# A change to a kernel

A Trainium2 kernel in raw Bass. Each change is traced through the code before it is run; then its result is given, and at the end why.

## The inputs

From the reference program:

~~~python
D_MODEL = 1024
BATCH = 1
SEQ = 512
DEPTH = 1
GRID_W = 64
CTX_LEN = 256
N_MIX_GROUPS = 4
D_GROUP = D_MODEL // N_MIX_GROUPS
D_MIX = N_MIX_GROUPS * D_GROUP
A_HEADS = 4
A_QK = 32
A_V = D_GROUP // A_HEADS
Q_BLOCK = 128
ROPE_BASE = 10000.0
B_HEADS = 4
B_DIM = D_GROUP // B_HEADS
WIN_R = 8
WIN_C = 16
POOL_SIZES = (2, 4, 8, 16)
POOL_CH = D_GROUP // len(POOL_SIZES)
HY_CH = D_GROUP
HY_ORDER = 2
HY_SHORT = 3
HY_BANDS = 16
HY_EMB = 1 + 2 * HY_BANDS
HY_HIDDEN = 64
HY_SIN_FREQ = 1.0
HY_MIN_DECAY = math.log(1e-2) / 1.5
HY_MAX_DECAY = math.log(1e-2) / 0.3
D_IN = 2 * A_HEADS * 2 * A_QK + A_HEADS * A_V + 3 * B_HEADS * B_DIM + D_GROUP + (HY_ORDER + 1) * HY_CH
N_EXPERTS = 16
N_EXPERT_GROUPS = 4
TOPK_GROUPS = 1
TOP_K = 2
D_EXPERT = 512
EPS = 1e-6
F32 = jnp.float32
ATTN_HEADS = 8
KV_HEADS = 2
Q_PER_KV = ATTN_HEADS // KV_HEADS
HEAD_DIM = 64
D_ATTN = ATTN_HEADS * HEAD_DIM
D_KV = KV_HEADS * HEAD_DIM
WINDOW = 128
BLOCK = 128
NUM_BUCKETS = 32
D_SSM = 512
def setup_inputs(seed=0):
    out = dict(first_inputs(seed))
    for name, value in second_inputs(seed + 1).items():
        if name != "x":
            out[name + "_2"] = value
    return out
def setup_inputs(seed=0):
    import zlib
    import numpy as np
    out = dict(_drawn_inputs(seed))
    spreads = {}
    factors = {'a_lambda': 8.0,
     'b_rpb': 8.0,
     'norm_gain_2': 8.0,
     'b_gate_2': 8.0,
     'attn_sink_2': 8.0,
     'rel_bias_table_2': 3.624,
     'ssm_a_re_2': 64.0,
     'ssm_a_im_2': 47.6,
     'ssm_log_dt_2': 49.744,
     'ssm_b_re_2': 64.0,
     'ssm_b_im_2': 64.0,
     'ssm_c_re_2': 64.0,
     'ssm_c_im_2': 64.0,
     'b_glu_2': 39.57}
    for name, (base, spread) in spreads.items():
        noise = np.random.default_rng([zlib.crc32(name.encode()), seed]).standard_normal(out[name].shape)
        drawn = base * np.exp(spread * noise) if base else spread * noise
        out[name] = jnp.asarray(drawn.astype(out[name].dtype))
    for name, factor in factors.items():
        out[name] = (out[name] * factor).astype(out[name].dtype)
    return out
~~~

## The kernel

This version passes the check below. Parts that the changes do not touch are left out, as marked.

~~~python
from contextlib import ExitStack
import math
import numpy as np
# ... lines 4 to 9 stand in the diff
P = 128
D = 1024
KD = D // P
T = 512
C = 256
TC = T + C
# ... lines 16 to 18 left out
SLAB = 4096
RING = 3
# ... lines 21 to 120 left out
class Units:
    def __init__(self, units):
        self.at, self.released = {}, {}
# ... lines 124 to 127 left out
        for n, (key, engine) in enumerate(units):
# ... lines 129 to 132 left out
    def slot(self, key):
        return self.at[key] % PSLOTS
    def full(self, key):
        return self.at[key] + 1
    def before(self, key):
        n = self.at[key] - PSLOTS
        return self.order[n] if n >= 0 else None
Q_SSM = 4
GP = 16
GQ = GP // Q_SSM
CH = 16
STEP = 8
# ... lines 145 to 151 left out
def ssm_units(i):
    q, r = i // ROUNDS, i % ROUNDS
    out = [("sy", q - 1)] if r == 0 and q else []
    if q < Q_SSM:
        out += {0: [("wt", q, 0)], 1: [("wt", q, 1)], 2: [("kern", q, 0)], 3: [("kern", q, 1)], 4: [("sv", q)]}.get(r, [])
    return out
def enumerate_rounds(n):
    i = 0
    for turn in turns("g", n):
# ... lines 161 to 164 left out
        elif turn == ("s", 1, 0):
            yield 0, None
def units_after_moe():
# ... lines 168 to 174 left out
    u += [(("gate", 0), "act"), (("gate", 1), "act"), (("glu", 0), "act"), (("glu", 1), "act")]
    for m in range(KD):
        u += [(("branch", m), "dve")]
        if m + 2 < KD:
            u += [(("gate", m + 2), "act")]
# ... lines 180 to 192 stand in the diff
        xT = sb("xT", [P, KD, T])
        hT = sb("hT", [P, KD, TC])
        ring = sb("ring", [P, RING, SLAB])
        vec = sb("vec", [P, NVEC])
        row = sb("row", [P, ROW["f_b3"][0]])
# ... lines 198 to 211 left out
        arena = sb("arena", [P, 26640 + 1056 + 512])
        mixT = hT[:, :, 0:T]
        def region(start, shape):
            n = int(np.prod(shape))
            assert start + n <= arena.shape[1], (start, shape)
            names = "abcd"[:len(shape)]
            flat = arena[:, start:start + n]
            if len(shape) == 1:
                return flat
            return flat.rearrange(f"p ({' '.join(names)}) -> p {' '.join(names)}",
                                  **{c: s for c, s in zip(names, shape)})
# ... lines 223 to 292 left out
        at = [0]
        def after(*shape):
            r = region(at[0], list(shape))
            at[0] += int(np.prod(shape))
            return r
        u_T, u_perm = after(4, T), after(4, T)
        z_a, z_s = after(4, T), after(4, T)
        attn_at = at[0]
        q_g, k_g, v_g = after(4, T), after(2, T), after(QT, P)
        g_bias, g_prob = after(2, WIN), after(2, WIN)
        ssm_p, ssm_asc, ssm_pow = after(15, 2 * GP), after(2, STEP + 1, 2 * GP), after(2, 2, GP, STEP + 1)
        ssm_B, ssm_C, ssm_Bb = after(2, 2, GQ, CH), after(2, 2, GQ, CH), after(2, 2 * GQ, CH)
        late_at = at[0]
        ssm_CA = [after(2, 2, GQ, (STEP + 1) * CH) for _ in range(2)]
        ssm_PB = [after(2, 2 * GQ, STEP * CH)]
        ssm_W = after(2, 2 * GQ, P)
        ssm_M = after(2 * GQ, P)
        ssm_K = after(2 * GQ, LAGS * CH)
        ssm_pt = after((STEP + 1) * CH * GQ)
        in_ring = [0]
        def ringed(*shape):
            n = int(np.prod(shape))
            flat = ring[:, 0:2].rearrange("p a b -> p (a b)")[:, in_ring[0]:in_ring[0] + n]
            in_ring[0] += n
            names = "abcd"[:len(shape)]
            return flat.rearrange(f"p ({' '.join(names)}) -> p {' '.join(names)}", **dict(zip(names, shape)))
        ssm_V, ssm_X = ringed(2, 2 * GQ, NCH), ringed(2, 2 * GQ, NCH)
        ssm_E, ssm_t, ssm_D = ringed(2, 2 * GQ, NCH), ringed(2, 2 * GQ, NCH), ringed(2 * GQ, NCH)
        ssm_PB.append(ringed(2, 2 * GQ, STEP * CH))
        ssm_Bb = [ssm_Bb, ringed(2, 2 * GQ, CH)]
# ... lines 323 to 332 stand in the diff
        def R(name):
            a, b = ROW[name]
            return row[:, a:b]
        s_filled = sem("s_filled")
        s_act_read = sem("s_act_read")
        s_dve_read = sem("s_dve_read")
# ... lines 339 to 422 left out
        s_yfull = sem("s_yfull")
        s_gelu = sem("s_gelu")
        s_ssm_out = sem("s_ssm_out")
        s_merged = sem("s_merged")
        s_x3 = sem("s_x3")
# ... lines 428 to 433 stand in the diff
        s_M = sem("s_M")
        s_yscr = sem("s_yscr")
        s_moe_w = [sem(f"s_moe_w{j}") for j in range(3)]
        s_gbias = [sem(f"s_gbias{j}") for j in range(2)]
        def bank(key, half):
            return PS[:, 2 * U.slot(key) + half, :]
# ... lines 440 to 442 left out
        def banks_free(eng, key):
            was = U.before(key)
            if was is not None:
                eng.wait_ge(s_act_read if U.by[was] == "act" else s_dve_read, U.released[was])
        def read(eng, key):
            eng.wait_ge(s_act_read if U.by[key] == "act" else s_dve_read, U.released[key])
        def filled(eng, key):
            eng.wait_ge(s_filled, U.full(key))
        def slab(key):
            n = slab_at[key]
            return ring[:, n % RING, :]
        def slab_here(eng, key):
            n = slab_at[key]
            eng.wait_ge(s_slab[n % RING], 16 * (n // RING + 1))
        last_unit = {**{("ada", j): ("ada", j) for j in range(12)}, ("w_in", 3): ("hy", 0), ("w_in", 4): ("hy", 2), ("w_in", 0): ("ak_ctx",),
                     ("w_in", 1): ("bq",), ("w_in", 2): ("bv", 1), ("w_out", 0): ("wo", 1), ("w_out", 1): ("wo", 3),
                     ("in2", 0): ("q", 1), ("in2", 1): ("u", 0), ("in2", 2): ("za", 0), ("in2", 3): ("zs", 0),
                     ("in2", 4): ("glu", 1), ("mg", 0): ("branch", 3), ("mg", 1): ("branch", 7),
                     **{("g", j): ("gate", 2 * j + 1) for j in range(4)},
                     ("out2", 0): ("o2", 1), ("out2", 1): ("o2", 3)}
        block = ctx.enter_context(nc.Block())
        @block.sync
        def _(sp):
# ... lines 466 to 472 left out
            def load(n):
# ... lines 474 to 477 left out
                sp.dma_start(ring[:, n % RING, :], slabs_d[n]).then_inc(s_slab[n % RING], 16)
            load(0)
            sp.dma_start(arena[:, R_HY:R_HY + 1024], row_d[:, ROW["f_b3"][0]:]).then_inc(s_decay_in, 16)
# ... lines 481 to 485 left out
            sp.dma_start(xT[:], xT_d).then_inc(s_x, 16)
            sp.dma_start(hT[:, :, T:TC], ctxT_d).then_inc(s_x, 16)
# ... lines 488 to 514 left out
            for n in range(3):
                sp.dma_start(ring[:, n], moe_d[n]).then_inc(s_moe_w[n], 16)
# ... lines 517 to 520 left out
            with sp.Fori(1, tiles) as j:
                e = sp.value_load(expert_i[0:1, bass.ds(j, 1)], min_val=0, max_val=EXPERTS - 1)
                sp.wait_ge(s_w1x, j)
                sp.dma_start(ring[:, 0], moe_d[bass.ds(3 * e, 1)].rearrange("a p c -> p (a c)")).then_inc(s_moe_w[0], 16)
                sp.wait_ge(s_w3x, j)
                sp.dma_start(ring[:, 1], moe_d[bass.ds(3 * e + 1, 1)].rearrange("a p c -> p (a c)")).then_inc(s_moe_w[1], 16)
                sp.wait_ge(s_moe_y, j)
                sp.dma_start(ring[:, 2], moe_d[bass.ds(3 * e + 2, 1)].rearrange("a p c -> p (a c)")).then_inc(s_moe_w[2], 16)
# ... lines 529 to 533 left out
            sp.dma_start(u_scr.rearrange("(q p) n -> p q n", p=P), u_perm).then_inc(s_uscr, 16)
# ... lines 535 to 563 left out
            sp.dma_start(u_perm, y_scr.rearrange("(q p) n -> p q n", p=P)).then_inc(s_yback, 16)
            for n in range(N_BEFORE_MOE + 7, len(SLABS)):
                load(n)
            for k in range(KD):
                sp.wait_ge(s_final, k + 1)
                sp.dma_start(out_d[:, k], hT[:, k, 0:T]).then_inc(s_out, 16)
            sp.wait_ge(s_out, 16 * KD)
        @block.gpsimd
        def _(pool):
# ... lines 573 to 588 left out
            W = T + 2 * POOL_PAD
            src, lo, hi = pool_u, 0, W
            for level, half in enumerate((1, 1, 2, 4)):
                dst = pool_s[:, level % 2]
                if level == 0:
                    a, b, lo, hi = src[:, :, lo:hi - 1], src[:, :, lo + 1:hi], lo + 1, hi
                else:
                    a, b, lo, hi = src[:, :, lo:hi - 2 * half], src[:, :, lo + 2 * half:hi], lo + half, hi - half
                nc.gpsimd.tensor_tensor(dst[:, :, lo:hi], a, b, ALU.add).then_inc(s_pool, 1)
# ... lines 598 to 607 left out
                nc.gpsimd.tensor_tensor(pool_d[rows, group, :], pool_d[rows, group, :],
                                        pool_u[rows, group, POOL_PAD:POOL_PAD + T], ALU.subtract).then_inc(s_pool_d, 1)
# ... lines 610 to 623 left out
            def take():
                pool.indirect_dma_start(out=taken, out_offset=None, in_=stream_rows,
                                        in_offset=bass.IndirectOffsetOnAxis(ap=tile_i, axis=0)).then_inc(s_taken, 16)
# ... lines 627 to 629 left out
            with pool.Fori(0, tiles) as j:
                pool.wait_ge(s_taken_tr, j + 1)
                pool.wait_ge(s_taken, 16 * j + 16)
                nc.gpsimd.tensor_copy(tile_i, tokens_i[:, bass.ds(j + 1, 1)]).then_inc(s_tile_i, 1)
                pool.wait_ge(s_tile_i, j + 2)
                pool.sem_inc(s_pool_go, 1)
                take()
            pool.wait_ge(s_rows, 16 * tiles + 16)
            pool.sem_inc(s_pool_go, 1)
# ... lines 639 to 646 left out
            def then(ins):
                did[0] += 1
                ins.then_inc(s_pool2, 1)
                pool.wait_ge(s_pool2, did[0])
            def times(out, x, y, op):
                then(nc.gpsimd.tensor_tensor(out, x, y, op))
            for q in range(Q_SSM):
                pairs = slice(GQ * q, GQ * q + GQ)
# ... lines 655 to 663 left out
                shape = [P, 2, GQ, CH]
# ... lines 665 to 676 left out
                for d in range(2):
                    shape = [P, GQ, STEP, CH]
# ... lines 679 to 689 left out
                    shape = [P, GQ, STEP + 1, CH]
# ... lines 691 to 700 left out
                pool.sem_inc(s_prep, 1)
        @block.scalar
        def _(act):
            steps = [0]
            def then(ins):
                steps[0] += 1
                ins.then_inc(s_act, 1)
                act.wait_ge(s_act, steps[0])
# ... lines 709 to 711 left out
            def ada_copy(j):
# ... lines 713 to 715 left out
                nc.scalar.activation(ada_row, bank(("ada", j), 0)[0:2, :], ACT.Copy).then_inc(s_act_read, 1)
# ... lines 717 to 730 left out
            def spectrum(f):
                filled(act, ("spec", f))
                nc.scalar.activation(spec[:, f].rearrange("p a b -> p (a b)"), both(("spec", f)),
                                     ACT.Copy).then_inc(s_act_read, 1)
# ... lines 735 to 737 left out
            for k in range(KD):
                if k % 4 == 0:
                    spectrum(k // 4)
                nc.scalar.activation(sq[:, k, 0:T], xT[:, k], ACT.Square).then_inc(s_sq, 1)
                nc.scalar.activation(sq[:, k, T:TC], hT[:, k, T:TC], ACT.Square).then_inc(s_sq, 1)
# ... lines 743 to 752 left out
            def copy_unit(key, dst, src, scale=1.0):
                filled(act, key)
                nc.scalar.activation(dst, src, ACT.Copy, scale=scale).then_inc(s_act_read, 1)
# ... lines 756 to 780 left out
            def out_tr(a, qt):
# ... lines 782 to 784 left out
                nc.scalar.activation(mixT[:, first:first + 2, P * qt:P * qt + P],
                                     bank(key, 0)[:, 0:2 * P].rearrange("p (a b) -> p a b", a=2),
                                     ACT.Copy).then_inc(s_act_read, 1)
            n = QT * HEADS
            for a in ("a", "b"):
                base = 0 if a == "a" else 2 * n
                for turn in turns(a, n):
                    key, reader = unit_of(a, turn)
                    i = turn[-1]
                    if turn[0] == "s":
                        _, i, c = turn
# ... lines 796 to 804 left out
                    elif turn[0] == "t":
# ... lines 806 to 810 left out
                        nc.scalar.activation(probT, both(key)[:, 0:TC], ACT.Copy).then_inc(s_act_read, 1)
                    elif turn[0] == "ada":
                        ada_copy(i)
                    elif turn[0] == "ot_a":
                        filled(act, key)
                        nc.scalar.activation(mixT[:, 0:2], both(key).rearrange("p (a b) -> p a b", a=2),
                                             ACT.Copy).then_inc(s_act_read, 1)
# ... lines 818 to 828 left out
            for k in range(KD):
                act.wait_ge(s_x1, k + 1)
                nc.scalar.activation(sq[:, k, 0:T], xT[:, k], ACT.Square).then_inc(s_sq, 1)
# ... lines 832 to 845 left out
            nc.scalar.activation(taken_flat, PS[:, 2:4, :].rearrange("p a b -> p (a b)"), ACT.Copy).then_inc(s_taken_T, 1)
            with act.Fori(0, tiles) as j:
# ... lines 848 to 850 left out
                nc.scalar.activation(taken_flat, PS[:, 2:4, :].rearrange("p a b -> p (a b)"),
                                     ACT.Copy).then_inc(s_taken_T, 1)
                act.wait_ge(s_moe_y, j + 1)
                act.wait_ge(s_rows, 16 * j + 16)
                nc.scalar.activation(y_tile[:, 0:512], PS[:, 6, :], ACT.Copy).then_inc(s_y_act, 1)
                act.wait_ge(s_y_act, j + 1)
                act.wait_ge(s_y_dve, j + 1)
                act.dma_start(y_rows[bass.ds(P * j, P), :], y_tile).then_inc(s_rows, 16)
            for j, key in enumerate((("n3",), ("n4",))):
                for k in range(KD):
                    act.wait_ge(s_x2, KD * j + k + 1)
                    nc.scalar.activation(sq[:, k, 0:T], xT[:, k], ACT.Square).then_inc(s_sq, 1)
# ... lines 863 to 878 left out
            nc.scalar.activation(v_g.rearrange("p a b -> p (a b)"), bank(key, 1), ACT.Copy).then_inc(s_act_read, 1)
# ... lines 880 to 886 left out
            def ssm_step(kind, q, j=None):
# ... lines 888 to 890 left out
                elif kind == "kern":
                    filled(act, key)
                    for g2 in range(2):
                        ins = nc.scalar.activation(
                            ssm_K[0:CH].rearrange("p (a b) c -> p a b c", b=2)[:, 2 * j:2 * j + 2, g2],
                            bank(key, g2)[0:CH, 0:2 * LAGS * CH].rearrange("p (a c) -> p a c", a=2), ACT.Copy)
                    ins.then_inc(s_act_read, 1)
                elif kind == "sv":
# ... lines 899 to 901 left out
                    for r in range(2):
                        src = bank(key, r).rearrange("p (a k) -> p a k", k=NCH)
                        nc.scalar.activation(ssm_V[:, r, 0:GQ], src[:, 0:GQ], ACT.Copy)
                        ins = nc.scalar.activation(ssm_V[:, r, GQ:, ::-1], src[:, GQ:], ACT.Copy)
                    ins.then_inc(s_act_read, 1)
                else:
                    filled(act, key)
                    for g2 in range(2):
                        for a_ in range(2):
                            dst = hT[:, 2 * q + a_, T:TC].rearrange("p (b g k) -> p b g k", b=2, g=2)[:, :, g2]
                            src = bank(key, g2)[:, 2 * NCH * a_:2 * NCH * a_ + 2 * NCH].rearrange("p (b k) -> p b k", b=2)
                            ins = nc.scalar.activation(dst, src, ACT.Copy)
                    ins.then_inc(s_act_read, 1)
            for round_, turn in enumerate_rounds(n):
# ... lines 916 to 919 left out
                key, _ = unit_of("g", turn)
                i = turn[1]
                cols = P * len(window(i % QT))
                if turn[0] == "s":
# ... lines 924 to 929 left out
                    nc.scalar.activation(g_prob[:, i % 2, 0:cols], bank(key, 0)[:, 0:cols], ACT.Exp,
                                         bias=stat[:, i % 8, 0:1], accum_out=stat[:, i % 8, 1:2]).then_inc(s_act_read, 1)
                elif turn[0] == "t":
# ... lines 933 to 935 left out
                    nc.scalar.activation(g_probT.rearrange("p a b -> p (a b)")[:, 0:cols], bank(key, 0)[:, 0:cols],
                                         ACT.Copy).then_inc(s_act_read, 1)
            def gate(m):
                key = ("gate", m)
                filled(act, key)
                if m >= 2:
                    act.wait_ge(s_merged, m - 1)
                for c in range(2):
# ... lines 944 to 950 stand in the diff
                nc.scalar.activation(u_T[:, c], u_T[:, c], ACT.Gelu_apprx_tanh).then_inc(s_gelu, 1)
            for j in range(2):
                key = ("glu", j)
                filled(act, key)
                for c in range(2):
# ... lines 956 to 963 stand in the diff
            root(7, rstd[:, 0:T])
        @block.vector
        def _(dve):
            steps = [0]
            def then(ins):
                steps[0] += 1
                ins.then_inc(s_dve, 1)
                dve.wait_ge(s_dve, steps[0])
            dve.wait_ge(s_small, 48)
            for j in range(2):
# ... lines 974 to 979 left out
                nc.vector.tensor_scalar(arg, bank(key, 0)[0:64, :], V(name)[0:64], None,
                                        ALU.add).then_inc(s_dve_read, 1)
# ... lines 982 to 989 left out
            def ada(j):
# ... lines 991 to 993 left out
                nc.vector.tensor_tensor(mod[:, a:b], bank(key, 0)[:, 0:8].rearrange("p (a b) -> p a b", b=2),
                                        V("ada_b", a, b)[:, :, None].broadcast_to([P, b - a, 2]),
                                        ALU.add).then_inc(s_dve_read, 1)
            ada(0)
            dve.wait_ge(s_decay_in, 32)
            for t in range(QT):
                key = ("f3", t)
                filled(dve, key)
                nc.vector.tensor_tensor(filt[:, t].rearrange("p a b c -> p (a b c)"), both(key),
                                        f_b3.rearrange("p a b c -> p (a b c)"), ALU.add).then_inc(s_dve_read, 1)
                read(dve, key)
                dve.sem_inc(s_filt_raw, 1)
# ... lines 1006 to 1009 left out
            for t in range(QT):
# ... lines 1011 to 1013 left out
                nc.vector.tensor_tensor(even_odd[:, 1, t], filt[:, t, :, 0], filt[:, t, :, 1],
                                        ALU.subtract).then_inc(s_eo, 1)
# ... lines 1016 to 1023 left out
            nc.vector.tensor_scalar(fnorm[:], bank(key, 0)[:, 0:8:2], EPS, None, ALU.add).then_inc(s_dve_read, 1)
            read(dve, key)
            dve.sem_inc(s_mean, 1)
# ... lines 1027 to 1029 left out
            def norm(key, n):
                filled(dve, key)
                nc.vector.tensor_scalar(rstd[:, 0:n], both(key)[:, 0:n], 1.0 / D, EPS, ALU.mult,
                                        ALU.add).then_inc(s_dve_read, 1)
                read(dve, key)
                dve.sem_inc(s_mean, 1)
# ... lines 1036 to 1048 left out
            for j in range(4):
# ... lines 1050 to 1056 left out
                if j % 2:
                    ins.then_inc(s_dve_read, 1)
# ... lines 1059 to 1071 left out
            def spectrum(o):
                for f in range(QT):
# ... lines 1074 to 1082 left out
                    nc.vector.tensor_tensor(hy_B, u, sin_f, ALU.mult).then_inc(s_dve_read, 1)
# ... lines 1084 to 1087 left out
            def gated(o):
# ... lines 1089 to 1091 left out
                for c in range(2):
# ... lines 1093 to 1097 left out
                    if c:
                        ins.then_inc(s_dve_read, 1)
# ... lines 1100 to 1132 left out
            def output(a, i):
                qt, h = i // HEADS, i % HEADS
                key = (a, "o", i)
                if a == "a":
                    filled(dve, key)
                    nc.vector.tensor_copy(o_a[:, qt, VD * h:VD * h + VD], bank(key, 0)[:, 0:VD]).then_inc(s_dve_read, 1)
                else:
# ... lines 1140 to 1146 left out
                    nc.vector.tensor_scalar(dst, bank(key, 0)[:, 0:VD], stat[:, j, 3:4], None,
                                            ALU.mult).then_inc(s_dve_read, 1)
# ... lines 1149 to 1184 left out
            for j in range(4):
                key = ("wo", j)
                filled(dve, key)
                for c in range(2):
# ... lines 1189 to 1191 left out
                    if c:
                        ins.then_inc(s_dve_read, 1)
                        read(dve, key)
                        dve.sem_inc(s_x1, 1)
# ... lines 1196 to 1208 left out
            nc.vector.tensor_tensor(rt_score, by_tile, rt_a[:, 0:QT, None].broadcast_to([P, QT, EXPERTS]),
                                    ALU.subtract).then_inc(s_dve_read, 1)
# ... lines 1211 to 1238 left out
            dve.sem_inc(s_picked, 1)
# ... lines 1240 to 1276 left out
            nc.vector.scalar_tensor_tensor(out=rk_slot, in0=rk_c, scalar=-float(P), in1=rank_of, op0=ALU.mult,
                                           op1=ALU.add).then_inc(s_dve_read, 1)
# ... lines 1279 to 1296 left out
            dve.sem_inc(s_route, 1)
# ... lines 1298 to 1301 left out
            dve.sem_inc(s_route, 1)
# ... lines 1303 to 1317 left out
            for j in range(4):
                key = ("y_tr", j)
                filled(dve, key)
                for c in range(2):
# ... lines 1322 to 1324 left out
                    if c:
                        ins.then_inc(s_dve_read, 1)
                        read(dve, key)
                        dve.sem_inc(s_x2, 1)
# ... lines 1329 to 1349 left out
            dve.sem_inc(s_ssm_a, 1)
# ... lines 1351 to 1358 left out
            dve.sem_inc(s_ssm_a, 1)
# ... lines 1360 to 1399 left out
            dve.sem_inc(s_ssm_par, 1)
            for c in range(4):
                if c % 2 == 0:
                    read(dve, ("u", c // 2))
                nc.vector.tensor_copy(u_perm[:, c].rearrange("p (s k) -> p s k", s=STEP),
                                      u_T[:, c].rearrange("p (k s) -> p s k", s=STEP)).then_inc(s_uperm, 1)
            n = GQA_HEADS * QT
            def g_max(i):
# ... lines 1408 to 1410 left out
                cols = P * len(w)
# ... lines 1412 to 1420 left out
            def g_norm(i):
                nb = i % QT
                cols = P * len(window(nb))
# ... lines 1424 to 1430 left out
            def g_out(i):
# ... lines 1432 to 1438 left out
                nc.vector.tensor_tensor(dst, bank(key, 0)[rows, 0:P], dst, ALU.mult).then_inc(s_dve_read, 1)
# ... lines 1440 to 1460 left out
            def turn_back(q):
# ... lines 1462 to 1467 left out
                then(nc.vector.tensor_tensor(v[:, 1], v[:, 1], ssm_t[:, 1], ALU.subtract))
# ... lines 1469 to 1473 left out
            def turn_forward(q):
# ... lines 1475 to 1479 left out
                for r in range(2):
                    then(nc.vector.tensor_tensor(ssm_D[:, :, 0:NCH - 1], z[:, 1 - r], e[:, 1], ALU.mult))
                    then(nc.vector.tensor_tensor(v[:, r, :, 1:NCH], v[:, r, :, 1:NCH], ssm_D[:, :, 0:NCH - 1],
                                                 ALU.subtract if r == 0 else ALU.add))
                if q:
                    filled(dve, ("sy", q - 1))
# ... lines 1486 to 1489 left out
            def states(i):
                q, r = i // ROUNDS, i % ROUNDS
                if q < Q_SSM:
                    if r == 1:
                        phases(q, (1, 2, 4, 8))
                    elif r == 2:
                        phases(q, (16, 32))
                    elif r == 3:
                        decays(q)
                    elif r == 5:
                        turn_back(q)
                    elif r == 6:
                        scans()
                    elif r == 7:
                        turn_forward(q)
            g_max(0)
            for i in range(n + 1):
                if i < n:
                    g_norm(i)
                if i + 1 < n:
                    g_max(i + 1)
# ... lines 1511 to 1516 stand in the diff
                nc.vector.scalar_tensor_tensor(out=u_T[:, c].rearrange("p (k s) -> p k s", s=STEP),
                                               in0=u_T[:, c].rearrange("p (k s) -> p k s", s=STEP),
                                               scalar=V("ssm_d", c, c + 1),
                                               in1=u_perm[:, c].rearrange("p (s k) -> p k s", s=STEP),
                                               op0=ALU.mult, op1=ALU.add).then_inc(s_yfull, 1)
            filled(dve, ("glu", 1))
            for c in range(4):
# ... lines 1524 to 1551 stand in the diff
                nc.vector.scalar_tensor_tensor(out=hT[:, k, 0:T], in0=xT[:, k], scalar=V("final_gain", k, k + 1),
                                               in1=rstd[:, 0:T], op0=ALU.mult, op1=ALU.mult).then_inc(s_final, 1)
        @block.tensor
        def _(pe):
            def start_unit(key):
                assert key == U.order[units_done[0]], (key, U.order[units_done[0]])
                units_done[0] += 1
                banks_free(pe, key)
            units_done = [0]
            def products(out, pairs, last=False):
                for n, (lhsT, rhs) in enumerate(pairs):
                    ins = nc.tensor.matmul(out, lhsT, rhs, start=(n == 0), stop=(n == len(pairs) - 1))
                if last:
                    ins.then_inc(s_filled, 1)
                return ins
            def ada(j):
# ... lines 1568 to 1571 left out
                slab_here(pe, key)
                w = slab(key).rearrange("p (k c) -> p k c", k=KD)
                products(bank(key, 0)[0:2, :], [(silu_c[:, k], w[:, k]) for k in range(KD)], last=True)
# ... lines 1575 to 1584 left out
            products(bank(key, 0)[0:64, :], [(f_w[0:HY_EMB, 0:64], z_emb[0:HY_EMB])], last=True)
# ... lines 1586 to 1589 left out
            products(bank(key, 0)[0:64, :], [(f_w[:, 64:128], f_small[:, 1])], last=True)
# ... lines 1591 to 1593 left out
            for t in range(QT):
                key = ("f3", t)
                start_unit(key)
                for o in range(2):
                    products(bank(key, o), [(f_small[:, 1, P * t:P * t + P], f_w[:, 128 + 512 * o:640 + 512 * o])],
                             last=(o == 1))
# ... lines 1600 to 1607 left out
            def spectra(f):
                key = ("spec", f)
                start_unit(key)
                for cs in range(2):
                    products(bank(key, cs), [(fwd[:, cs, t, P * f:P * f + P],
                                              even_odd[:, cs, t].rearrange("p a b -> p (a b)")) for t in range(QT)],
                             last=(cs == 1))
# ... lines 1615 to 1620 left out
            for j in range(4):
                o, c = j // 2, j % 2
                products(bank(key, 0)[:, 2 * j:2 * j + 2],
                         [(filt[:, t, o, d, P * c:P * c + P], ones[:, 0:2]) for t in range(QT) for d in range(2)],
                         last=(j == 3))
# ... lines 1626 to 1634 left out
            def chunk(w, col, ctx_cols, out, last, first_time=False):
                cols = slice(T, TC) if ctx_cols else slice(0, T)
# ... lines 1637 to 1649 left out
            def tokens(name, w, col):
                for j in range(2):
# ... lines 1652 to 1654 left out
                    for t in tiles:
                        products(both(key)[:, 256 * (t % 4):256 * (t % 4) + 256],
                                 [(hT[:, k, P * t:P * t + P], w[:, k, col:col + 256]) for k in range(KD)],
                                 last=(t == tiles[-1]))
# ... lines 1659 to 1719 left out
            def scores(a, i, c):
# ... lines 1721 to 1726 left out
                lo = 64 * (h % 2) + 32 * c
# ... lines 1728 to 1730 left out
                products(bank(key, 1)[:, 0:C], [(q[rows, h // 2, P * qt:P * qt + P], k[rows, h // 2, T:TC])],
                         last=True)
# ... lines 1733 to 1739 left out
            for a in ("a", "b"):
                for turn in turns(a, n):
                    key, _ = unit_of(a, turn)
# ... lines 1743 to 1782 left out
            for j in range(4):
# ... lines 1784 to 1790 left out
                for c in range(2):
                    col = 256 * (j % 2) + P * c
# ... lines 1793 to 1834 left out
            with pe.Fori(0, tiles) as j:
                pe.wait_ge(s_taken_T, j + 1)
                pe.wait_ge(s_moe_w[0], 16 * j + 16)
                products(PS[:, 0, :], [(taken_T[:, k], w1[:, k]) for k in range(KD)]).then_inc(s_w1x, 1)
                pe.wait_ge(s_moe_w[1], 16 * j + 16)
                products(PS[:, 1, :], [(taken_T[:, k], w3[:, k]) for k in range(KD)]).then_inc(s_w3x, 1)
# ... lines 1841 to 1870 left out
            def features(key, parts):
                start_unit(key)
                for c, (w, col) in enumerate(parts):
                    products(bank(key, c), [(w[:, k, col:col + P], hT[:, k, 0:T]) for k in range(KD)],
                             last=(c == len(parts) - 1))
# ... lines 1876 to 1941 left out
            def ssm_sy(q):
                CA = ssm_CA[q % 2]
                key = ("sy", q)
# ... lines 1945 to 1947 left out
                for g2 in range(2):
                    rows = slice(64 * g2, 64 * g2 + 64)
                    for gp in range(GQ):
                        g = 2 * (GQ * q + gp) + g2
                        ins = products(bank(key, g2)[:, NCH * gp:NCH * gp + NCH],
# ... lines 1953 to 1956 left out
            ssm = dict(wt=ssm_wt, kern=ssm_kern, sv=ssm_sv, sy=ssm_sy)
            n = GQA_HEADS * QT
            def g_scores(i):
# ... lines 1960 to 1967 left out
                products(bank(key, 0)[:, 0:P * len(w)], [(q_g[rows, h // 2, P * nb:P * nb + P], k)], last=True)
            for round_, turn in enumerate_rounds(n):
# ... lines 1970 to 1973 left out
                key, _ = unit_of("g", turn)
# ... lines 1975 to 1979 left out
                elif turn[0] == "t":
# ... lines 1981 to 1985 left out
                    ins.then_inc(s_filled, 1)
                else:
                    start_unit(key)
                    read(pe, ("g", "t", i))
                    rows = slice(64 * (h % 2), 64 * (h % 2) + 64)
# ... lines 1991 to 2003 stand in the diff
                if j == 0:
                    pe.wait_ge(s_gelu, 4)
# ... lines 2006 to 2033 stand in the diff
    inv_freq = 10000.0 ** (-np.arange(QKD // 4, dtype=np.float32) / np.float32(QKD // 4))
    ang = np.concatenate([(t // GRID_W).astype(np.float32)[:, None] * inv_freq,
                          (t % GRID_W).astype(np.float32)[:, None] * inv_freq], axis=-1)
    ang = ang.astype(np.float32).astype(np.float64)
    feature = np.arange(P) % 16
# ... lines 2039 to 2055 left out
    for g, w in enumerate((2, 4, 8, 16)):
# ... lines 2057 to 2066 left out
def k_major(w, cols):
    return w.reshape(-1, P, cols).transpose(1, 0, 2).reshape(P, -1)
def slabs_of(a):
    out = []
    for name, j in SLABS:
        if name == "ada":
            out.append(k_major(a["ada_w"][0][:, 512 * j:512 * j + 512], 512))
        elif name == "w_in":
            out.append(k_major(a["w_in"][0][:, 512 * j:512 * j + 512], 512))
        elif name == "w_out":
            out.append(k_major(a["w_out"][0][:, 512 * j:512 * j + 512], 512))
        elif name == "in2":
# ... lines 2079 to 2131 left out
    key = np.arange(GRID_W)
# ... lines 2133 to 2182 left out
~~~

## The check

Each version is built for the chip and then run in the instruction-level simulator with its race detector on. The run must end, and the outputs must be finite and agree with the reference within bounds. A version can fail by a data race, a semaphore race, a deadlock, NaN or inf, wrong values, a read of memory that it has not written, or a refusal by the build. The simulator fills memory that was never written with NaN and refuses most reads of bytes that still belong to an earlier tile.

## Change 1, to the kernel above

~~~diff
--- before.py
+++ after.py
@@ -4,6 +4,7 @@
 import concourse.bass as bass
 from concourse import mybir
 F32 = mybir.dt.float32
+F32R = mybir.dt.float32r
 ALU = mybir.AluOpType
 ACT = mybir.ActivationFunctionType
 AX_X = mybir.AxisListType.X
@@ -180,13 +181,23 @@
     u += [(("o2", j), "dve") for j in range(4)]
     u += [(("n5",), "dve")]
     return u
+def split_units():
+    u = [("gate", 0), ("gate", 1)]
+    for m in range(KD):
+        u += [("branch", m)] + ([("gate", m + 2)] if m + 2 < KD else [])
+    return u + [("o2", j) for j in range(4)]
 def two_blocks(nc, xT_d, ctxT_d, slabs_d, vec_d, row_d, small_d, tab_d, bias_b_d, moe_d, g_bias_d, ssm_B_d,
                ssm_C_d, u_scr, y_scr, token_list, stream_rows, y_rows, out_d):
     U = Units(units_of_block_one() + units_after_moe())
     slab_at = {k: n for n, k in enumerate(SLABS)}
     with ExitStack() as ctx:
+        twin = {}
         def sb(name, shape):
-            return ctx.enter_context(nc.sbuf_tensor(name, shape, F32))
+            start = nc.sbuf_base
+            whole = ctx.enter_context(nc.sbuf_tensor(name, shape, F32))
+            if name in ("hT", "ring", "arena"):
+                twin[name] = nc.alloc_sbuf_tensor_at(name + "_r", shape, F32R, offset=start)
+            return whole
         def sem(name):
             return ctx.enter_context(nc.semaphore(name))
         PS = ctx.enter_context(nc.psum_tensor("PS", [P, 2 * PSLOTS, 512], F32))
@@ -323,10 +334,26 @@
         g_probT = ringed(3, P)
         assert in_ring[0] <= 2 * SLAB
         at[0] = late_at
+        at[0] = attn_at
         merged, gate_s, glu_s = after(KD, T), after(2, 2, T), after(4, T)
+        h_hi, merged_hi, w_hi = after(KD, T), after(KD, T), after(2, KD, P)
+        u_hi, z_hi = u_perm, glu_s
         sq2 = region(0, [KD, T])
         def U_g(g):
             return hT[:, g // 4, T + NCH * (g % 4):T + NCH * (g % 4) + NCH]
+        def rounded(x):
+            return bass.AP(twin[x.tensor.name], x.offset, x.ap)
+        def split_weights(key):
+            name, m = key
+            if name == "branch":
+                n = ("mg", m // 4)
+                w = slab(n).rearrange("p (b k c) -> p b k c", b=2, k=4)
+                return n, [w[:, c, :, P * (m % 4):P * (m % 4) + P] for c in range(2)]
+            n = ("g" if name == "gate" else "out2", m // 2)
+            w = slab(n).rearrange("p (k c) -> p k c", k=KD)
+            cols = [P * (m % 2), 256 + P * (m % 2)] if name == "gate" else [256 * (m % 2), 256 * (m % 2) + P]
+            return n, [w[:, :, c:c + P] for c in cols]
+        SPLIT = split_units()
         def V(name, lo=0, hi=None):
             a, b = VEC[name]
             return vec[:, a + lo:(b if hi is None else a + hi)]
@@ -428,6 +455,12 @@
         s_final = sem("s_final")
         s_out = sem("s_out")
         s_uscr = sem("s_uscr")
+        s_chunk = sem("s_chunk")
+        s_w_hi = sem("s_w_hi")
+        s_w_lo = sem("s_w_lo")
+        s_h_hi, s_h_lo = sem("s_h_hi"), sem("s_h_lo")
+        s_uz_hi, s_uz_lo = sem("s_uz_hi"), sem("s_uz_lo")
+        s_m_hi, s_m_lo = sem("s_m_hi"), sem("s_m_lo")
         s_ug = sem("s_ug")
         s_bc = sem("s_bc")
         s_prep = sem("s_prep")
@@ -944,7 +977,23 @@
                     ins = nc.scalar.activation(gate_s[:, m % 2, c], bank(key, c), ACT.Sigmoid,
                                                bias=V("b_gate", KD * c + m, KD * c + m + 1))
                 ins.then_inc(s_act_read, 1)
+            def high(n):
+                key, whole = split_weights(SPLIT[n])
+                slab_here(act, key)
+                for c, w in enumerate(whole):
+                    if n:
+                        if c == 0:
+                            act.wait_ge(s_chunk, n)
+                        else:
+                            filled(act, SPLIT[n - 1])
+                    nc.scalar.activation(rounded(w_hi[:, c, 0:w.shape[1]]), w, ACT.Copy).then_inc(s_w_hi, 1)
+            filled(act, ("sy", Q_SSM - 1))
+            for k in range(KD):
+                nc.scalar.activation(rounded(h_hi[:, k]), hT[:, k, 0:T], ACT.Copy).then_inc(s_h_hi, 1)
+            high(0)
+            high(1)
             gate(0)
+            high(2)
             gate(1)
             for c in range(4):
                 act.wait_ge(s_yfull, c + 1)
@@ -956,8 +1005,23 @@
                     ins = nc.scalar.activation(glu_s[:, 2 * j + c], bank(key, c), ACT.Sigmoid,
                                                bias=V("b_glu", 2 * j + c, 2 * j + c + 1))
                 ins.then_inc(s_act_read, 1)
-            for m in range(2, KD):
-                gate(m)
+            for c in range(4):
+                act.wait_ge(s_ssm_out, c + 1)
+                nc.scalar.activation(rounded(u_hi[:, c]), u_T[:, c], ACT.Copy).then_inc(s_uz_hi, 1)
+                nc.scalar.activation(rounded(z_hi[:, c]), z_a[:, c], ACT.Copy).then_inc(s_uz_hi, 1)
+            def merged_high(m):
+                act.wait_ge(s_merged, m + 1)
+                nc.scalar.activation(rounded(merged_hi[:, m]), merged[:, m], ACT.Copy).then_inc(s_m_hi, 1)
+            for n in range(2, len(SPLIT)):
+                name, m = SPLIT[n]
+                if (name, m) == ("o2", 0):
+                    merged_high(KD - 1)
+                if n + 1 < len(SPLIT):
+                    high(n + 1)
+                if name == "gate":
+                    gate(m)
+                elif name == "branch" and m:
+                    merged_high(m - 1)
             for k in range(KD):
                 act.wait_ge(s_x3, k + 1)
                 nc.scalar.activation(sq2[:, k], xT[:, k], ACT.Square).then_inc(s_sq, 1)
@@ -1511,6 +1575,16 @@
                 if i >= 1:
                     g_out(i - 1)
                 states(i)
+            def low(n):
+                _, whole = split_weights(SPLIT[n])
+                for c, w in enumerate(whole):
+                    dve.wait_ge(s_w_hi, 2 * n + c + 1)
+                    nc.vector.tensor_tensor(rounded(w), w, w_hi[:, c, 0:w.shape[1]], ALU.subtract).then_inc(s_w_lo, 1)
+            for k in range(KD):
+                dve.wait_ge(s_h_hi, k + 1)
+                nc.vector.tensor_tensor(rounded(hT[:, k, 0:T]), hT[:, k, 0:T], h_hi[:, k], ALU.subtract).then_inc(s_h_lo, 1)
+            for n in range(3):
+                low(n)
             for c in range(4):
                 if c == 0:
                     dve.wait_ge(s_yback, 16)
@@ -1524,28 +1598,41 @@
                 read(dve, ("glu", c // 2))
                 then(nc.vector.tensor_tensor(u_T[:, c], u_T[:, c], glu_s[:, c], ALU.mult))
                 nc.vector.tensor_tensor(u_T[:, c], u_T[:, c], z_s[:, c], ALU.mult).then_inc(s_ssm_out, 1)
-            for m in range(KD):
-                key = ("branch", m)
-                read(dve, ("gate", m))
-                filled(dve, key)
-                then(nc.vector.tensor_tensor(gate_s[:, m % 2, 0], gate_s[:, m % 2, 0], bank(key, 0), ALU.mult))
-                nc.vector.tensor_tensor(gate_s[:, m % 2, 1], gate_s[:, m % 2, 1], bank(key, 1),
-                                        ALU.mult).then_inc(s_dve_read, 1)
-                read(dve, key)
-                nc.vector.tensor_tensor(merged[:, m], gate_s[:, m % 2, 0], gate_s[:, m % 2, 1],
-                                        ALU.add).then_inc(s_merged, 1)
-            for j in range(4):
-                key = ("o2", j)
-                filled(dve, key)
-                for c in range(2):
-                    k = 2 * j + c
-                    ins = nc.vector.tensor_tensor(xT[:, k], bank(key, c), xT[:, k], ALU.add)
-                    if c:
-                        ins.then_inc(s_dve_read, 1)
-                        read(dve, key)
-                        dve.sem_inc(s_x3, 1)
-                    else:
-                        ins.then_inc(s_x3, 1)
+            for c in range(4):
+                dve.wait_ge(s_uz_hi, 2 * c + 2)
+                nc.vector.tensor_tensor(rounded(u_T[:, c]), u_T[:, c], u_hi[:, c], ALU.subtract).then_inc(s_uz_lo, 1)
+                nc.vector.tensor_tensor(rounded(z_a[:, c]), z_a[:, c], z_hi[:, c], ALU.subtract).then_inc(s_uz_lo, 1)
+            def merged_low(m):
+                dve.wait_ge(s_m_hi, m + 1)
+                nc.vector.tensor_tensor(rounded(merged[:, m]), merged[:, m], merged_hi[:, m], ALU.subtract).then_inc(s_m_lo, 1)
+            for n in range(2, len(SPLIT)):
+                name, m = key = SPLIT[n]
+                if key == ("o2", 0):
+                    merged_low(KD - 1)
+                if n + 1 < len(SPLIT):
+                    low(n + 1)
+                if name == "branch":
+                    read(dve, ("gate", m))
+                    filled(dve, key)
+                    then(nc.vector.tensor_tensor(gate_s[:, m % 2, 0], gate_s[:, m % 2, 0], bank(key, 0), ALU.mult))
+                    nc.vector.tensor_tensor(gate_s[:, m % 2, 1], gate_s[:, m % 2, 1], bank(key, 1),
+                                            ALU.mult).then_inc(s_dve_read, 1)
+                    read(dve, key)
+                    nc.vector.tensor_tensor(merged[:, m], gate_s[:, m % 2, 0], gate_s[:, m % 2, 1],
+                                            ALU.add).then_inc(s_merged, 1)
+                    if m:
+                        merged_low(m - 1)
+                elif name == "o2":
+                    filled(dve, key)
+                    for c in range(2):
+                        k = 2 * m + c
+                        ins = nc.vector.tensor_tensor(xT[:, k], bank(key, c), xT[:, k], ALU.add)
+                        if c:
+                            ins.then_inc(s_dve_read, 1)
+                            read(dve, key)
+                            dve.sem_inc(s_x3, 1)
+                        else:
+                            ins.then_inc(s_x3, 1)
             norm(("n5",), T)
             inverse(7, rstd[:, 0:T])
             for k in range(KD):
@@ -1991,13 +2078,34 @@
                     kv = h // 4
                     products(bank(key, 0)[rows, 0:P],
                              [(v_g[:, t, 64 * kv:64 * kv + 64], g_probT[:, j]) for j, t in enumerate(w)], last=True)
-            def gate(m):
-                slab_here(pe, ("g", m // 2))
-                w = slab(("g", m // 2)).rearrange("p (k c) -> p k c", k=KD)
-                at = P * (m % 2)
-                features(("gate", m), [(w, at), (w, 256 + at)])
-            gate(0)
-            gate(1)
+            def split_unit(n):
+                name, m = key = SPLIT[n]
+                start_unit(key)
+                _, whole = split_weights(key)
+                if key == ("gate", 0):
+                    pe.wait_ge(s_h_lo, KD)
+                elif key == ("branch", 0):
+                    pe.wait_ge(s_uz_lo, 8)
+                elif key == ("o2", 0):
+                    pe.wait_ge(s_m_lo, KD)
+                for c, w in enumerate(whole):
+                    if name == "gate":
+                        hi, lo = h_hi, hT[:, :, 0:T]
+                    elif name == "o2":
+                        hi, lo = merged_hi, merged
+                    else:
+                        hi, lo = (z_hi, z_a) if c == 0 else (u_hi, u_T)
+                    pe.wait_ge(s_w_lo, 2 * n + c + 1)
+                    pairs = []
+                    for k in range(w.shape[1]):
+                        w_h, w_l = rounded(w_hi[:, c, k]), rounded(w[:, k])
+                        x_h, x_l = rounded(hi[:, k]), rounded(lo[:, k])
+                        pairs += [(w_h, x_h), (w_h, x_l), (w_l, x_h)]
+                    ins = products(bank(key, c), pairs, last=(c == 1))
+                    if c == 0:
+                        ins.then_inc(s_chunk, 1)
+            split_unit(0)
+            split_unit(1)
             for j in range(2):
                 key = ("glu", j)
                 start_unit(key)
@@ -2006,28 +2114,8 @@
                 for c in range(2):
                     at = 256 * j + P * c
                     products(bank(key, c), [(w_glu[:, k, at:at + P], u_T[:, k]) for k in range(4)], last=(c == 1))
-            for m in range(KD):
-                slab_here(pe, ("mg", m // 4))
-                w = slab(("mg", m // 4)).rearrange("p (b k c) -> p b k c", b=2, k=4)
-                key = ("branch", m)
-                start_unit(key)
-                if m == 0:
-                    pe.wait_ge(s_ssm_out, 4)
-                at = P * (m % 4)
-                for c, x in enumerate((z_a, u_T)):
-                    products(bank(key, c), [(w[:, c, k, at:at + P], x[:, k]) for k in range(4)], last=(c == 1))
-                if m + 2 < KD:
-                    gate(m + 2)
-            for j in range(4):
-                key = ("o2", j)
-                start_unit(key)
-                if j == 0:
-                    pe.wait_ge(s_merged, KD)
-                slab_here(pe, ("out2", j // 2))
-                w = slab(("out2", j // 2)).rearrange("p (k c) -> p k c", k=KD)
-                for c in range(2):
-                    col = 256 * (j % 2) + P * c
-                    products(bank(key, c), [(w[:, k, col:col + P], merged[:, k]) for k in range(KD)], last=(c == 1))
+            for n in range(2, len(SPLIT)):
+                split_unit(n)
             square_sums(("n5",), sq2, 5 * KD)
 def shape_tables():
     t = np.arange(T)
~~~

### Trace

**Step 1. The hunks in order.**
- Imports: adds `F32R`.
- `split_units()`: 20 keys, without glu. `sb` makes F32R aliases for `hT`, `ring` and `arena`.
- Arena: `at[0] = attn_at`; adds `h_hi`, `merged_hi`, `w_hi`; `u_hi` is `u_perm`, `z_hi` is `glu_s`. Adds `rounded`, `split_weights`.
- Nine new semaphores.
- ACT: `high`, the h split, `u_hi`/`z_hi`, `merged_high`, one loop over SPLIT.
- DVE: `low`, in-place low parts of hT, u_T, z_a, merged and slabs; branch and o2 moved into one loop.
- PE: `split_unit`, three products per k, `s_chunk`.

**Step 2. Does the arena hold it, and is anything live underneath?** `attn_at` is 4 × 2048 = 8192. merged runs to 12288, gate_s to 14336, glu_s to 16384, h_hi to 20480, merged_hi to 24576, w_hi to 26624. The arena has 26640+1056+512 = 28208, so it fits. Old tenants: q_g 8192–10240, k_g to 11264, v_g to 11776, then the bias and probability buffers and SSM tables. With WIN = 384 (suggested by `g_probT = ringed(3, P)`), `late_at` is 15712, CA ends at 20320, PB at 22368, W at 24416, M at 25440, and K follows.

h_hi covers CA and some PB; w_hi covers M and K. ACT writes both after `filled(act, ("sy", Q_SSM - 1))`. The last sy is the last SSM consumer, and the TensorE page says matmuls finish in program order, so earlier PE reads are over. gate_s covers g_prob and ssm_p, and is written after gate 0 fills; PE takes gate 0 only after all g units and `s_h_lo >= 8`, which DVE emits after its `states` loop. merged is written later still. No live tenant is hit.

**Step 3. Is hT still needed whole when DVE overwrites it?** `rounded(hT[:, k, 0:T])` is written after `s_h_hi >= k+1`, hence after sy 3. The features that read columns 0:T precede it on PE. `U_g` and the y copies use columns T and up, untouched. The final write to hT follows n5, after every gate product. Ordered.

**Step 4. Are the aliases and operands legal?** `rounded` keeps offset and pattern; each twin has the same shape and element size, so element indices agree. The address is `nc.sbuf_base` taken before the allocation; if the allocator aligned upward, the twin would be shifted. Those lines are unseen, and nothing printed shows such a shift. Every PE operand in `split_unit` has an F32R producer: w_hi, h_hi, u_hi, z_hi, merged_hi from ACT; slabs, hT, u_T, z_a, merged from DVE. Outputs are 128 partitions × 512 fp32, one bank. Both DVE inputs start at partition 0, so the mixed-quadrant rule is met. In-place subtracts use identical input and output addresses.

**Step 5. Indices of the weights.** Gate 3: slab ("g",1), columns 128 and 384, shape [P,8,128], as `at` and `256 + at` before. Branch 5: slab ("mg",1), `w[:, c, :, 128:256]`, four k; c=0 pairs z, c=1 pairs u, as before. o2 3: slab ("out2",1), columns 256 and 384. Each column block belongs to one unit, so none is subtracted twice. hi·hi + hi·lo + lo·hi drops only lo·lo, which is tiny, so the values should hold.

**Step 6. Is w_hi, one buffer, reused too early?** `high(n)` writes half 0 after `s_chunk >= n` and half 1 after `filled(SPLIT[n-1])`. At n=1 these are the first chunk and the end of gate 0. DVE's reads of unit n-1 are covered too, since PE waited `s_w_lo >= 2*(n-1)+c+1` first. `s_chunk` rises once per unit, so 7 means units 0 to 6. Only one engine increments each new semaphore, so its waits cannot be met by another engine's increments.

**Step 7. Does the start deadlock?** ACT: h_hi, high 0, high 1, gate 0, high 2, gate 1. DVE: eight h lows, low 0, 1, 2, then yfull. PE unit 0 needs h_lo 8 and w_lo 1, 2, all available; high 1 follows it, low 1 follows that, then unit 1, high 2, low 2. high 2 sits before glu on ACT and needs slab ("mg",0). Could that slab wait for glu 1?

By order of use the post-MoE slabs are in2 0 to in2 4, then g0, then mg0: index 6. `load` reuses the slot three back, an in2 slab of the features, not in2 4. The later loop begins at `N_BEFORE_MOE + 7`, so mg0 is loaded earlier, in left-out SP lines. The printed facts show no circle.

**Step 8. glu and the u/z splits.** DVE increments yfull, ACT does Gelu, PE glu, ACT sigmoid, DVE ssm_out. ACT then writes `u_hi[:, c]` and `z_hi[:, c]` after `s_ssm_out >= c+1`. u_perm chunk c was read before yfull c+1; glu_s chunk c was read by an op whose `then` wait precedes ssm_out. DVE's low writes wait `s_uz_hi >= 2*c+2`. Branch 0 waits `s_uz_lo >= 8`: four chunks times two increments. z_a's g_out writes are counted in `s_dve_read` and pass through the bank waits to glu's fill. Closed.

**Step 9. The main loop.** With PSLOTS = 4, as banks up to 6 and `2 * PSLOTS` suggest: n=2, ACT high 3 waits chunk 3 and branch 0 filled; DVE low 3, then branch 0, merged 1. n=3, high 4 after gate 2 filled, then gate 2 waits merged 1, already due. n=4, low 5 needs high 5, which follows gate 2 and branch 1's fill; `merged_high(0)` follows high 5, and `merged_low(0)` follows DVE's branch 1. Branch 2's slot comes from branch 0, released by DVE at n=2.

Middle, n=10 (branch 4): high 10 needs mg1, whose slot frees at branch 3, unit 8; ACT reaches it at n=9. Passable.

End: n=15, high 16 after branch 7, then merged_high 6; DVE low 16, branch 7, merged 8, low 6. n=16, both do merged part 7 first; PE o2 0 has s_m_lo 8 and w_lo 33, 34; only then high 17 and low 17. At n=17 high 18 needs out2 1, freed by branch 7. n=19 prefetches nothing.

**Step 10. Unit counts and the tail.** PE calls gate 0, gate 1, glu 0, glu 1, then SPLIT from 2; this is the order in `units_after_moe`, so the assert holds. ACT and DVE release units in the old order. merged in-place lows wait `s_m_hi`. sq2 covers u_T and u_perm, rewritten only after s_x3, past all branch reads.

**Step 11. Weighing.** No printed line gives a race, circle or wrong index. The remaining doubts are the alias address and how the builder treats F32R. The riskiest access is the in-place slab write in `low`, closed by `dve.wait_ge(s_w_hi, 2 * n + c + 1)` before it and `pe.wait_ge(s_w_lo, 2 * n + c + 1)` after it. The forecast is a pass.

Verdict before the run: it passes the check (chance of passing: 77 in 100).

### Result

The version read memory that it had not written, or went out of bounds.

~~~text
RuntimeError: Attempt to read data for sbuf tensor arena (id: 27) accessed memory that's potentially conflicting with
  - arena_r_51 (line 199, 
~~~

## Trying a fix

The message refuses a read through `arena` (id 27) because its bytes conflict with `arena_r_51`, allocated at line 199, the `alloc_sbuf_tensor_at` line in `sb`; the rest is cut, so the reading instruction is not named. ScalarE writes `h_hi`, `w_hi`, `u_hi`, `z_hi` and `merged_hi` through `rounded`, hence through the twin. VectorE then subtracts those bytes through the plain `arena` view. The first such read is likely `h_hi[:, k]`, after `s_h_hi`. The semaphores order it, but the simulator follows bytes by tensor handle, and the last writer was the other handle. The repair must make each reader use its writer's handle. TensorE already does; the four kinds of VectorE subtract, holding five reads, do not. Their first inputs were written through the plain tensors and stay as they are.

~~~diff
--- before.py
+++ after.py
@@ -1580,8 +1580,8 @@
                 for c, w in enumerate(whole):
                     dve.wait_ge(s_w_hi, 2 * n + c + 1)
-                    nc.vector.tensor_tensor(rounded(w), w, w_hi[:, c, 0:w.shape[1]], ALU.subtract).then_inc(s_w_lo, 1)
+                    nc.vector.tensor_tensor(rounded(w), w, rounded(w_hi[:, c, 0:w.shape[1]]), ALU.subtract).then_inc(s_w_lo, 1)
             for k in range(KD):
                 dve.wait_ge(s_h_hi, k + 1)
-                nc.vector.tensor_tensor(rounded(hT[:, k, 0:T]), hT[:, k, 0:T], h_hi[:, k], ALU.subtract).then_inc(s_h_lo, 1)
+                nc.vector.tensor_tensor(rounded(hT[:, k, 0:T]), hT[:, k, 0:T], rounded(h_hi[:, k]), ALU.subtract).then_inc(s_h_lo, 1)
             for n in range(3):
                 low(n)
@@ -1601,9 +1601,9 @@
             for c in range(4):
                 dve.wait_ge(s_uz_hi, 2 * c + 2)
-                nc.vector.tensor_tensor(rounded(u_T[:, c]), u_T[:, c], u_hi[:, c], ALU.subtract).then_inc(s_uz_lo, 1)
-                nc.vector.tensor_tensor(rounded(z_a[:, c]), z_a[:, c], z_hi[:, c], ALU.subtract).then_inc(s_uz_lo, 1)
+                nc.vector.tensor_tensor(rounded(u_T[:, c]), u_T[:, c], rounded(u_hi[:, c]), ALU.subtract).then_inc(s_uz_lo, 1)
+                nc.vector.tensor_tensor(rounded(z_a[:, c]), z_a[:, c], rounded(z_hi[:, c]), ALU.subtract).then_inc(s_uz_lo, 1)
             def merged_low(m):
                 dve.wait_ge(s_m_hi, m + 1)
-                nc.vector.tensor_tensor(rounded(merged[:, m]), merged[:, m], merged_hi[:, m], ALU.subtract).then_inc(s_m_lo, 1)
+                nc.vector.tensor_tensor(rounded(merged[:, m]), merged[:, m], rounded(merged_hi[:, m]), ALU.subtract).then_inc(s_m_lo, 1)
             for n in range(2, len(SPLIT)):
                 name, m = key = SPLIT[n]
~~~

Every byte written through a twin is then read through that twin until a plain write replaces it, and no count, address or wait changes. The new risk is a VectorE input of `F32R` beside one of `F32`. The larger doubt is the cut message: if the mere overlap of the twin with `arena` is refused, an earlier plain read fails the same way. A pass is somewhat more likely than not. Chance of passing: 60 in 100.

The patched version passed the check.

The run confirms that five reads through the writer's handle satisfy the check; none was tested alone, and the version was not run on a chip. It also clears the forecast's doubt: overlap by itself is not refused, and an `F32R` input beside an `F32` one passes. The patch quiets the check while the program does the same work in the same order. It gives up no overlap and no part of the change.

## Why change 1 failed

The check keeps track of which tensor last wrote SBUF bytes, and it refuses most reads through another tensor's handle at the same address. The printed part of the message does not state this rule in full, but the rule fits it and both runs. Before the change each of `hT`, `ring` and `arena` had only its own handle, so reader and writer agreed.

By the code, the bytes are the same and the semaphore already orders them, so only the checker objects. No chip run is shown.

The trace in hindsight. Step 4 went wrong. It asked "Are the aliases and operands legal?" and listed "Every PE operand in `split_unit` has an F32R producer". For DVE it checked only start partitions and in-place addresses, and never asked under which name DVE reads the high parts. The printed lines show the mismatch: the write is `rounded(w_hi[:, c, 0:w.shape[1]])`, while the read in `low` is `w_hi[:, c, 0:w.shape[1]]`.

Steps 6 and 8 passed such reads on semaphore order alone. Step 11 then named the slab write in `low` as the riskiest access, although the third operand of that very instruction has the fault.

Step 2 left two new overlaps unchecked. By its own addresses, merged_hi, 20480 to 24576, covers most of PB, all of W up to its end at 24416, and the start of M. glu_s, 14336 to 16384, covers the last SSM tables before `late_at` at 15712 and the start of CA. Both are written only after sy 3, and the patched version passes with them unchanged.

To carry over. When a change lays a second tensor handle over existing bytes, list for every read the handle that last wrote those bytes, on every engine and not only PE. A wait between two handles does not satisfy this simulator's ownership check.
